# A change to a kernel

A Trainium2 kernel in raw Bass. Each change is traced through the code before it is run; then its result is given, and at the end why.

## The inputs

From the reference program:

~~~python
D_MODEL = 1024
BATCH = 1
SEQ = 512
DEPTH = 1
MEM_LEN = 256
HEAD_DIM = 64
ATTN_WIDTH = D_MODEL // 2
N_Q_HEADS = ATTN_WIDTH // HEAD_DIM
N_KV_HEADS = N_Q_HEADS // 4
Q_PER_KV = N_Q_HEADS // N_KV_HEADS
WINDOW = 128
BLOCK = 128
CONV_CH = D_MODEL // 4
CONV_WIDTH = 31
MEM_WIDTH = D_MODEL // 4
N_MEM_HEADS = MEM_WIDTH // HEAD_DIM
MIX_WIDTH = ATTN_WIDTH + CONV_CH + MEM_WIDTH
ROPE_THETA = 500000.0
ROPE_DIM = HEAD_DIM // 4
D_FF = 256 * math.ceil(8 * D_MODEL / 3 / 256)
EPS = 1e-6
Q_COLS = N_Q_HEADS * HEAD_DIM
KV_COLS = N_KV_HEADS * HEAD_DIM
GLU_COLS = 2 * CONV_CH
MQ_COLS = N_MEM_HEADS * HEAD_DIM
IN_COLS = Q_COLS + 2 * KV_COLS + GLU_COLS + MQ_COLS
SPLITS = [Q_COLS, Q_COLS + KV_COLS, Q_COLS + 2 * KV_COLS, Q_COLS + 2 * KV_COLS + GLU_COLS]
DEPTH_2 = 2
N_MIXERS = 2
N_HEADS = 16
N_KV_HEADS_2 = 4
GROUP = N_HEADS // N_KV_HEADS_2
IDX_HEADS = 8
IDX_DIM = 64
TOPK_MAX = 256
Q_BLOCK = 128
ROPE_THETA_2 = 10000.0
CONV_WIDTH_2 = 3
NORM_EPS = 1e-6
def setup_inputs(seed=0):
    out = dict(first_inputs(seed))
    for name, value in second_inputs(seed + 1).items():
        if name != "x":
            out[name + "_2"] = value
    return out
def setup_inputs(seed=0):
    import zlib
    import numpy as np
    out = dict(_drawn_inputs(seed))
    spreads = {}
    factors = {'g_q': 7.972,
     'g_k': 7.877,
     'sinks': 64.0,
     'b_dw': 3.859,
     'g_conv_ln': 2.918,
     'b_conv_ln': 8.0,
     'g_mem': 8.0,
     'g_mq': 8.0,
     'g_mk': 8.0,
     'norm1_g_2': 4.602,
     'norm2_g_2': 7.299,
     'attn_q_norm_g_2': 8.0,
     'attn_k_norm_g_2': 8.0,
     'idx_k_ln_g_2': 8.0,
     'idx_k_ln_b_2': 8.0}
    for name, (base, spread) in spreads.items():
        noise = np.random.default_rng([zlib.crc32(name.encode()), seed]).standard_normal(out[name].shape)
        drawn = base * np.exp(spread * noise) if base else spread * noise
        out[name] = __import__('jax').numpy.asarray(drawn.astype(out[name].dtype))
    for name, factor in factors.items():
        out[name] = (out[name] * factor).astype(out[name].dtype)
    return out
~~~

## The kernel

This version passes the check below. Parts that the changes do not touch are left out, as marked.

~~~python
from contextlib import ExitStack
import math
import numpy as np
import concourse.bass as bass
from concourse import mybir
ALU = mybir.AluOpType
ACT = mybir.ActivationFunctionType
F32 = mybir.dt.float32
F32R = mybir.dt.float32r
I32 = mybir.dt.int32
AX_X = mybir.AxisListType.X
P = 128
T = 512
D = 1024
KC = D // P
FF = 2816
FC = FF // P
M = 256
TT = T // P
# ... lines 20 to 26 stand in the diff
DOWN_JOBS = 4 * KC
ADA = 512
ADA_STEPS = 2 * 6 * D // ADA
ADA_PER_FFN = 8
CONV_A = 31
# ... lines 32 to 40 left out
NO_SINK = -3e38
# ... lines 42 to 59 left out
class Marks:
    def __init__(self, sem, keys):
        self.sem, self.keys, self.given = sem, list(keys), 0
        self.value = {k: n + 1 for n, k in enumerate(self.keys)}
        assert len(self.value) == len(self.keys)
    def at(self, key):
        assert self.keys[self.given] == key, (key, self.keys[self.given])
        self.given += 1
        return self.sem
def build(nc, A, out):
    ctx = ExitStack()
    with ctx:
        def sem(name):
            return ctx.enter_context(nc.semaphore(name))
        def keep(name, cols, dt=F32):
            return ctx.enter_context(nc.sbuf_tensor(name, [P, cols], dt))
        x = keep("x", KC * T)
        h_hi = keep("h_hi", KC * T, F32R)
        h_lo = keep("h_lo", KC * T, F32R)
# ... lines 79 to 85 left out
        ones = keep("ones", P)
# ... lines 87 to 90 left out
        flat = keep("flat", 3 * KC)
        tiny = keep("tiny", 2)
# ... lines 93 to 98 stand in the diff
            with ExitStack() as s:
                return [s.enter_context(nc.sbuf_tensor(n, [P, c], dt)) for n, c, dt in wanted]
        hid_hi, hid_lo = stage_memory([("hid_hi", FC * T, F32R), ("hid_lo", FC * T, F32R)])
        (matsA, memx, mh_hi, mh_lo, qA, kA, vA, mq, mk, mv, cosA, sinA, glu, conv, sig, smA, pA, pTA, qnA, hsA, hrA,
         ropA, zeroA) = stage_memory([
# ... lines 104 to 122 stand in the diff
            return t[:, k * width:(k + 1) * width]
        def col(name, n=0, count=1):
            at = COLS[name][0] + n
            return cols[:, at:at + count]
        def f32(ap):
            return ap.bitcast(F32)
# ... lines 129 to 135 stand in the diff
        for stage, count in (("ffn0", UP_JOBS + DOWN_JOBS), ("mixA", len(TILES_A)), ("outA", KC),
                             ("ffn1", UP_JOBS + DOWN_JOBS), ("mixB", len(TILES_B)), ("outB", KC),
# ... lines 138 to 140 left out
            at += count
        JOBS = at
# ... lines 143 to 149 stand in the diff
        w_lo_done = sem("w_lo_done")
        job_done = sem("job_done")
# ... lines 152 to 176 left out
        def has_norm(t):
            return t[:2] in ("kA", "qA", "mq", "mk", "kB", "qB", "ki")
        def has_rope(t):
# ... lines 180 to 187 stand in the diff
            for t in tiles:
# ... lines 189 to 204 stand in the diff
        u_negmax = Marks(sem("u_negmax"), UNITS)
        u_exp = Marks(sem("u_exp"), UNITS)
        u_inv = Marks(sem("u_inv"), UNITS)
        u_prob = Marks(sem("u_prob"), UNITS)
        u_turned = Marks(sem("u_turned"), UNITS)
# ... lines 210 to 217 stand in the diff
        i_sum = Marks(sem("i_sum"), IDX)
        TOPS = []
        for b in range(1, TT):
# ... lines 221 to 237 stand in the diff
            if n >= 0:
                eng.wait_ge(marks.sem, n + 1)
        block = ctx.enter_context(nc.Block())
        @block.sync
        def _(sp):
# ... lines 243 to 258 left out
            def project(stage, count):
                J = first_job[stage]
                with sp.Fori(0, count // 4) as i:
                    for s in range(4):
# ... lines 263 to 269 stand in the diff
            ffn(1)
            J = first_job["mixB"]
            for t, name in enumerate(TILES_B):
                width = KC * 8 if name == "wi" else WT
# ... lines 274 to 305 left out
        def _(pe):
# ... lines 307 to 363 left out
            def project(stage, r, ready_sem, ready, hi=h_hi, lo=h_lo):
                J = first_job[stage]
                with pe.Fori(0, KC // 4) as i:
                    for s in range(4):
# ... lines 368 to 371 left out
                        product(None, bank(s), [(weights(J + s, k), (chunk(hi, k), chunk(lo, k))) for k in range(KC)],
                                True, True)\
                            .then_inc(job_done, 1)
            def freed(tiles, m):
# ... lines 376 to 378 left out
                if is_token_major(t) or t == "ki" or t[0] == "g":
# ... lines 380 to 385 stand in the diff
                t, js = tiles[m], first_job[stage] + m
# ... lines 387 to 389 left out
                dest = bank(m % 4)
# ... lines 391 to 401 left out
                elif is_token_major(t):
                    width = 8 if t == "wi" else P
                    for q in range(TT):
                        mm = product(ready if q == 0 else None, dest[:, q * width:(q + 1) * width],
                                     [(moving(k, q * P, P), weights(js, k, width)) for k in range(KC)], True, True)
                else:
                    mm = product(ready, dest, [(weights(js, k), moving(k)) for k in range(KC)], True, True)
                mm.then_inc(job_done, 1)
# ... lines 410 to 445 stand in the diff
                U = UNITS.index(unit)
                after(pe, u_pt, unit)
                G = GROUPS.index((kind, j))
                if b == 0 and half == 0 and G >= 2:
                    after(pe, g_lo, GROUPS[G - 2])
                dest = bank(4 + G % 2)[half * HD:(half + 1) * HD, b * P:(b + 1) * P]
# ... lines 452 to 459 left out
            for m in range(len(TILES_A) + 2):
# ... lines 461 to 464 left out
                if m >= 2 and has_rope(TILES_A[m - 2]):
                    head_turn(TILES_A[m - 2], matsA, "pair_a", qnA)
                if m == 4:
# ... lines 468 to 481 stand in the diff
                if kind == "win":
# ... lines 483 to 488 left out
            def valuesA(unit):
                kind, j, b, half = unit
# ... lines 491 to 493 left out
                else:
                    vs = [mv[:, (j * MT + q) * P + half * HD:(j * MT + q) * P + (half + 1) * HD] for q in range(MT)]
# ... lines 496 to 501 stand in the diff
            ffn(1)
# ... lines 503 to 560 left out
        def _(act):
# ... lines 562 to 619 left out
            def tables(which, rop, sin, cos):
# ... lines 621 to 624 left out
                act.activation(cos[:, :], rop[:, T:2 * T], ACT.Sin, bias=tiny[:, 1:2], scale=-1.0)\
                    .then_inc(a_misc.at((which, "cos")), 1)
            def head_square(t, js, hs, src=None):
                n = h_sq.value[t] - 1
# ... lines 629 to 651 stand in the diff
                U = UNITS.index(unit)
                after(act, u_turned, unit)
                after_nth(act, u_out, U - 2)
                act.activation(pT[:, (U % 2) * width:(U % 2) * width + n], bank(2 + U % 2)[:, 0:n], ACT.Copy)\
                    .then_inc(u_pt.at(unit), 1)
            def group_high(kind, j, dest):
                G = GROUPS.index((kind, j))
# ... lines 659 to 678 stand in the diff
                act.activation(chunk(w_hi, j, WT), chunk(w_raw, j, WT), ACT.Copy).then_inc(w_hi_done, 1)
# ... lines 680 to 684 left out
            act.activation(qA[:, :], memx[:, :], ACT.Square).then_inc(a_misc.at("mem_sq"), 1)
            J = first_job["mixA"]
            for m in range(len(TILES_A) + 2):
                if m < len(TILES_A):
                    t = TILES_A[m]
# ... lines 690 to 695 stand in the diff
                        dest = vA[:, :] if t == "vA" else chunk(mv, int(t[2]), M)
                        act.activation(dest, bank(m % 4)[:, 0:W], ACT.Copy).then_inc(evac.at(t), 1)
                    elif t[0] == "g":
                        act.wait_ge(job_done, J + m + 1 + RING)
# ... lines 700 to 707 stand in the diff
                        .then_inc(a_misc.at("mem_std"), 1)
# ... lines 709 to 728 stand in the diff
            project("outA", 2)
# ... lines 730 to 734 left out
            for m in range(len(TILES_B) + 2):
                if m < len(TILES_B):
# ... lines 737 to 741 left out
                    elif t == "wi":
                        act.wait_ge(job_done, J + m + 1 + RING)
                        act.activation(wi[:, :], bank(m % 4)[:, 0:TT * 8], ACT.Copy, scale=WI_SCALE)\
                            .then_inc(evac.at(t), 1)
                    elif t[:2] == "vB":
                        act.wait_ge(job_done, J + m + 1 + RING)
# ... lines 748 to 759 stand in the diff
                    n = (b + 1) * P
                    for h in range(8):
                        I = IDX.index((b, h))
                        after(act, i_score, (b, h))
# ... lines 764 to 769 stand in the diff
            norm(5, modc[:, 6 * KC:7 * KC])
# ... lines 771 to 785 left out
        def _(dve):
# ... lines 787 to 898 left out
                dve.tensor_copy(two, one.bitcast(I32)).then_inc(did("pos"), 1)
# ... lines 900 to 910 left out
            def head_norm(t, js, gain, hr, dest, src=None, bias=None):
                W = M if t[:2] == "mk" else T
                after(dve, h_std, t)
                dve.reciprocal(hr[:, 0:W], hr[:, 0:W]).then_inc(h_rstd.at(t), 1)
                after(dve, h_rstd, t)
                if has_rope(t):
                    after_nth(dve, h_sin, h_rot.value[t] - 3)
                if bias is None:
                    dve.scalar_tensor_tensor(dest, bank(js % 4)[:, 0:W], gain, hr[:, 0:W], ALU.mult, ALU.mult)\
                        .then_inc(h_normed.at(t), 1)
                else:
                    dve.scalar_tensor_tensor(dest, src, gain, hr[:, 0:W], ALU.mult, ALU.mult)\
                        .then_inc(d_misc.at("ki_g"), 1)
                    after(dve, d_misc, "ki_g")
# ... lines 925 to 947 stand in the diff
                    dve.tensor_scalar(small[:, 4 + s:5 + s], small[:, s:s + 1], sink, -SCALE, ALU.max, ALU.mult)\
                        .then_inc(u_negmax.at(unit), 1)
                else:
                    dve.tensor_scalar(small[:, 4 + s:5 + s], small[:, s:s + 1], -SCALE, None, ALU.mult)\
# ... lines 952 to 958 stand in the diff
                dve.tensor_scalar(p[:, at:at + n], p[:, at:at + n], small[:, 12 + s:13 + s], None, ALU.mult)\
                    .then_inc(u_prob.at(unit), 1)
            def group_low(kind, j, dest):
                G = GROUPS.index((kind, j))
                after(dve, g_hi, (kind, j))
# ... lines 964 to 976 stand in the diff
            dve.memset(tiny[:, 1:2], math.pi / 2).then_inc(hid_done, 2)
# ... lines 978 to 999 left out
            dve.memset(glu[:, PAD_A + T:2 * PAD_A + T], 0.0)
# ... lines 1001 to 1018 stand in the diff
                    lead(J + m)
                    if t[0] == "a":
                        c = int(t[1])
                        after(dve, evac, f"g{c}")
# ... lines 1023 to 1032 stand in the diff
                    head_rope(t, qnA, ropA, sinA, cosA, kA[:, :] if t == "kA" else chunk(qA, int(t[2])))
                if m == 1:
                    after(dve, a_misc, "mem_sq")
                    dve.tensor_reduce(ssum[:, 0:M], qA[:, :].rearrange("p (k t) -> p t k", k=KC), AX_X, ALU.add)\
                        .then_inc(d_misc.at("mem_sum"), 1)
                if m == 6:
# ... lines 1039 to 1041 left out
                    for k in range(KC):
                        dve.scalar_tensor_tensor(chunk(memx, k, M), chunk(memx, k, M), col("g_mem", k), ssum[:, M:2 * M],
                                                 ALU.mult, ALU.mult).then_inc(d_misc.at(("mem", k)), 1)
                if m == 8:
# ... lines 1046 to 1078 stand in the diff
                      lambda kind, j: j if kind == "win" else 6 + j)
            project("outA", 2, whole)
# ... lines 1081 to 1123 left out
            for m in range(len(TILES_B) + 2):
                if m < len(TILES_B):
                    lead(J + m)
                if m == 1:
                    after(dve, p_misc, "ki_total")
                    dve.scalar_tensor_tensor(kraw[:, :], bank(6), -1.0 / HD, kraw[:, :], ALU.mult, ALU.add)\
                        .then_inc(d_misc.at("ki_ctr"), 1)
                if m == 2:
# ... lines 1132 to 1143 stand in the diff
                    t = TILES_B[m - 2]
                    whole_of = {"kB": kB, "qB": qB, "qi": qi}[t[:2]]
# ... lines 1146 to 1154 left out
                    take_top(3, range((m - 14) * 4, (m - 13) * 4))
            def maskB(unit):
# ... lines 1157 to 1168 stand in the diff
            gains(2, "n1_1", 7, 24)
# ... lines 1170 to 1213 left out
        for which, width, theta, n in ((2, 16, 500000.0, 0), (3, HD, 10000.0, 1)):
# ... lines 1215 to 1234 left out
def layout(v):
    a = {}
    mats, freq = matrices()
# ... lines 1238 to 1263 left out
    q, k, vv, u, mq = np.split(w, [512, 640, 768, 1280], axis=1)
# ... lines 1265 to 1271 stand in the diff
    w = g["attn_w_in_2"][0]
    q, k, vv, qi, ki, wi = np.split(w, [1024, 1280, 1536, 2048, 2112], axis=1)
# ... lines 1274 to 1297 left out
~~~

## The check

Each version is built for the chip and then run in the instruction-level simulator with its race detector on. The run must end, and the outputs must be finite and agree with the reference within bounds. A version can fail by a data race, a semaphore race, a deadlock, NaN or inf, wrong values, a read of memory that it has not written, or a refusal by the build. The simulator fills memory that was never written with NaN and refuses most reads of bytes that still belong to an earlier tile.

## Change 1, to the kernel above

~~~diff
--- before.py
+++ after.py
@@ -20,7 +20,7 @@
 MT = M // P
 HD = 64
 RING = 4
-LEAD = 2
+LEAD = 3
 WT = KC * P
 DOWN_CUTS = (0, 6, 12, 17, 22)
 UP_JOBS = 2 * FC
@@ -93,6 +93,8 @@
         sink8 = keep("sink8", 8)
         small = keep("small", 4 * 4)
         top8 = keep("top8", 8)
+        qstd = keep("qstd", 8 * 8)
+        qinv = keep("qinv", 8 * 8)
         wi = keep("wi", TT * 8)
         ps = ctx.enter_context(nc.psum_tensor("ps", [P, 8 * T], F32))
         def stage_memory(wanted):
@@ -104,19 +106,20 @@
             ("matsA", NMATS, F32), ("memx", KC * M, F32), ("mh_hi", KC * M, F32R), ("mh_lo", KC * M, F32R),
             ("qA", 4 * T, F32), ("kA", T, F32), ("vA", TT * P, F32), ("mq", 2 * T, F32), ("mk", 2 * M, F32),
             ("mv", 2 * MT * P, F32), ("cosA", T, F32), ("sinA", T, F32), ("glu", 2 * (PAD_A + T), F32),
-            ("conv", 2 * T, F32), ("sig", T, F32), ("smA", 2 * (M + 8), F32), ("pA", 3 * (M + 8), F32),
+            ("conv", 2 * T, F32), ("sig", T, F32), ("smA", 2 * (M + 8), F32), ("pA", 4 * (M + 8), F32),
             ("pTA", 2 * M, F32), ("qnA", 2 * T, F32), ("hsA", 2 * T, F32), ("hrA", T, F32), ("ropA", 2 * T, F32),
             ("zeroA", M, F32)])
         (matsB, qB, kB, vB, qi, ki, cosB, sinB, dmask, score, relu, smB, pB, pTB, qnB, hsB, hrB, ropB, kraw) = \
             stage_memory([
                 ("matsB", NMATS, F32), ("qB", 8 * T, F32), ("kB", 2 * T, F32), ("vB", TT * 2 * P, F32),
                 ("qi", 4 * T, F32), ("ki", T, F32), ("cosB", T, F32), ("sinB", T, F32), ("dmask", 9 * P, F32),
-                ("score", 9 * P, F32), ("relu", 2 * T, F32), ("smB", 2 * T, F32), ("pB", 3 * T, F32),
+                ("score", 9 * P, F32), ("relu", 2 * T, F32), ("smB", 2 * T, F32), ("pB", 4 * T, F32),
                 ("pTB", 2 * T, F32), ("qnB", 2 * T, F32), ("hsB", 2 * T, F32), ("hrB", T, F32), ("ropB", 2 * T, F32),
                 ("kraw", T, F32)])
         zc, c_sb, tap, y_hi, y_lo = stage_memory([
             ("zc", 2 * (PAD_B + T), F32), ("c_sb", 2 * T, F32), ("tap", 2 * T, F32), ("y_hi", KC * T, F32R),
             ("y_lo", KC * T, F32R)])
+        SCORE_BANKS = (0, 1, 6)
         def bank(n):
             return ps[:, n * T:(n + 1) * T]
         def chunk(t, k, width=T):
@@ -129,7 +132,7 @@
         UNITS_A = [("win", j, b, half) for j in range(4) for b in range(TT) for half in range(2)]
         UNITS_A += [("mem", j, b, half) for j in range(2) for b in range(TT) for half in range(2)]
         UNITS_B = [("dsa", j, b, half) for j in range(8) for b in range(TT) for half in range(2)]
-        TILES_A = ["vA", "kA", "qA0", "qA1", "qA2", "qA3", "g0", "a0", "g1", "a1", "mq0", "mq1",
+        TILES_A = ["g0", "a0", "g1", "a1", "vA", "kA", "qA0", "qA1", "qA2", "qA3", "mq0", "mq1",
                    "mk0", "mk1", "mv0", "mv1"]
         TILES_B = ["ki", "wi", "qi0", "qi1", "qi2", "qi3", "vB0", "vB1", "kB0", "kB1"] + [f"qB{t}" for t in range(8)]
         first_job, at = {}, 0
@@ -143,7 +146,7 @@
         WEIGHTS = {"outA": "w_out", "outB": "w_out_b", "outC": "w_out_c", "mixA": "w_mix", "mixB": "w_mix_b",
                    "mixC": "w_mix_c"}
         consts_in = sem("consts_in")
-        x_in = sem("x_in")
+        x_in = [sem(f"x_in{k}") for k in range(KC)]
         stage_in = sem("stage_in")
         w_in = [sem(f"w_in{s}") for s in range(RING)]
         w_hi_done = sem("w_hi_done")
@@ -180,8 +183,12 @@
             return t[:2] in ("kA", "qA", "kB", "qB", "ki", "qi")
         def is_token_major(t):
             return t[:2] in ("vA", "mv", "vB", "wi")
+        def is_query(t):
+            return t[:2] in ("qA", "mq", "qB")
         HEADS = [t for t in TILES_A + TILES_B if has_norm(t) or has_rope(t)]
-        NORMS = [t for t in HEADS if has_norm(t)]
+        NORMS = [t for t in HEADS if has_norm(t) and not is_query(t)]
+        SQUARES = [t for t in HEADS if has_norm(t)]
+        SCALED = [t for t in HEADS if is_query(t) or t[:2] == "qi"]
         ROPES = [t for t in HEADS if has_rope(t)]
         def in_step_order(tiles, late):
             keyed = []
@@ -189,16 +196,18 @@
                 lists = TILES_A if t in TILES_A else TILES_B
                 keyed.append((lists is TILES_B, lists.index(t) + (late if t == "ki" else 0), t))
             return [t for _, _, t in sorted(keyed, key=lambda k: k[:2])]
-        h_sq = Marks(sem("h_sq"), in_step_order(NORMS, 1.5))
-        h_sum = Marks(sem("h_sum"), in_step_order(NORMS, 1.5))
+        h_sq = Marks(sem("h_sq"), in_step_order(SQUARES, 1.5))
+        sq_read = Marks(sem("sq_read"), in_step_order(SQUARES, 1.5))
+        h_scaled = Marks(sem("h_scaled"), SCALED)
         h_std = Marks(sem("h_std"), in_step_order(NORMS, 1.5))
         h_rstd = Marks(sem("h_rstd"), in_step_order(NORMS, 1.5))
-        h_normed = Marks(sem("h_normed"), in_step_order(HEADS, 1.5))
+        h_normed = Marks(sem("h_normed"), in_step_order(NORMS, 1.5))
         h_rot = Marks(sem("h_rot"), in_step_order(ROPES, 1.5))
         h_sin = Marks(sem("h_sin"), in_step_order(ROPES, 1.5))
         h_roped = Marks(sem("h_roped"), in_step_order(ROPES, 1.5))
         evac = Marks(sem("evac"), [t for t in TILES_A + TILES_B if is_token_major(t) or t == "ki" or t[0] == "g"])
         glu_done = Marks(sem("glu_done"), ["a0", "a1"])
+        QUERIES = [t for t in TILES_A if is_query(t)], [t for t in TILES_B if is_query(t)]
         UNITS = UNITS_A + UNITS_B
         u_score = Marks(sem("u_score"), UNITS)
         u_masked = Marks(sem("u_masked"), UNITS)
@@ -210,8 +219,8 @@
         u_pt = Marks(sem("u_pt"), UNITS)
         u_out = Marks(sem("u_out"), UNITS)
         GROUPS = [("win", j) for j in range(4)] + [("mem", j) for j in range(2)] + [("dsa", j) for j in range(8)]
-        g_hi = Marks(sem("g_hi"), ["c0", "c1"] + GROUPS)
-        g_lo = Marks(sem("g_lo"), ["c0", "c1"] + GROUPS)
+        g_hi = Marks(sem("g_hi"), GROUPS[:1] + ["c0", "c1"] + GROUPS[1:])
+        g_lo = Marks(sem("g_lo"), GROUPS[:1] + ["c0", "c1"] + GROUPS[1:])
         IDX = [(b, h) for b in range(1, TT) for h in range(8)]
         i_score = Marks(sem("i_score"), IDX)
         i_relu = Marks(sem("i_relu"), IDX)
@@ -221,17 +230,19 @@
             TOPS += [(b, "tri")] + [(b, r, s) for r in range(ROUNDS) for s in ("max", "take")] + [(b, "mask")]
         top = Marks(sem("top"), TOPS)
         TAB = ["ang", "turns", "whole", "r1", "r2", "r3", "clamp"]
+        d_conv = Marks(sem("d_conv"), [(t, c) for t in range(CONV_A) for c in range(2)])
         d_misc = Marks(sem("d_misc"),
                        [("tabA", s) for s in ["pos"] + TAB] + ["mem_sum", "mem_rstd"] +
                        [("mem", k) for k in range(KC)] + ["mem_lo"] +
-                       [("conv", t, c) for t in range(CONV_A) for c in range(2)] +
-                       ["ctr0", "ctr1", "conv_rstd", "conv_n0", "conv_n1", "geff0", "geff1"] +
-                       [("tabB", s) for s in ["pos"] + TAB] + ["ki_ctr", "ki_g", "geff2", "geff3"])
+                       ["qinvA", "ctr0", "ctr1", "conv_rstd", "conv_n0", "conv_n1", "geff0", "geff1"] +
+                       [("tabB", s) for s in ["pos"] + TAB] + ["ki_ctr", "ki_g", "qinvB", "geff2", "geff3"])
         a_misc = Marks(sem("a_misc"),
-                       ["sink8", ("tabA", "sin"), ("tabA", "abs"), ("tabA", "cos"), "mem_sq", "mem_std", "mem_hi",
+                       ["sink8", ("tabA", "sin"), ("tabA", "abs"), ("tabA", "cos"), "mem_sq", "mem_std", "mem_hi", "stdA",
                         "conv_sq0", "conv_sq1", "conv_std", "conv_y0", "conv_y1",
-                        ("tabB", "sin"), ("tabB", "abs"), ("tabB", "cos")])
+                        ("tabB", "sin"), ("tabB", "abs"), ("tabB", "cos"), "stdB"])
         p_misc = Marks(sem("p_misc"), ["mem_total", "conv_total", "conv_var", "ki_total"])
+        def turned_of(t, qn):
+            return chunk(qn, (h_rot.value[t] - 1) % 2)
         def after(eng, marks, key):
             eng.wait_ge(marks.sem, marks.value[key])
         def after_nth(eng, marks, n):
@@ -263,7 +274,7 @@
                         load(J + s, i, 4, tile_of(WEIGHTS[stage], i * 4 + s))
             sp.dma_start(cols[:, :], A["cols"]).then_inc(consts_in, 16)
             for k in range(KC):
-                sp.dma_start(chunk(x, k), A["x"][k]).then_inc(x_in, 16)
+                sp.dma_start(chunk(x, k), A["x"][k]).then_inc(x_in[k], 16)
             ffn(0)
             project("mixA", len(TILES_A))
             project("outA", KC)
@@ -380,6 +391,8 @@
                     after(pe, evac, t)
                 elif t[0] == "a":
                     after(pe, glu_done, t)
+                elif is_query(t) or t[:2] == "qi":
+                    after(pe, h_scaled, t)
                 else:
                     after(pe, h_normed, t)
             def tile_job(tiles, stage, m, n_norm):
@@ -410,36 +423,53 @@
             def head_sum(t, mats):
                 after(pe, h_sq, t)
                 n = h_sq.value[t] - 1
-                after_nth(pe, h_std, n - 1)
+                hs = hsA if mats is matsA else hsB
+                if is_query(t):
+                    if t == "qB0":
+                        after(pe, h_std, "kB1")
+                    q = QUERIES[t[1] == "B"].index(t)
+                    for b in range(TT):
+                        at = q * 2 * TT + b * 2
+                        mm = pe.matmul(bank(4 if t[1] == "B" else 7)[:, at:at + 2],
+                                       hs[:, (n % 2) * T + b * P:(n % 2) * T + (b + 1) * P], mats[:, P:2 * P:HD],
+                                       start=True, stop=True)
+                    mm.then_inc(sq_read.at(t), 1)
+                    return
+                after_nth(pe, h_std, h_std.value[t] - 2)
                 W = M if t[:2] == "mk" else T
-                pe.matmul(bank(4)[:, 0:W], mats[:, P:2 * P], (hsA if mats is matsA else hsB)[:, (n % 2) * T:(n % 2) * T + W],
-                          start=True, stop=True).then_inc(h_sum.at(t), 1)
+                pe.matmul(bank(4)[:, 0:W], mats[:, P:2 * P], hs[:, (n % 2) * T:(n % 2) * T + W],
+                          start=True, stop=True).then_inc(sq_read.at(t), 1)
             def head_turn(t, mats, which, qn):
-                after(pe, h_normed, t)
+                after(pe, h_scaled if t in h_scaled.value else h_normed, t)
                 n = h_rot.value[t] - 1
                 after_nth(pe, h_sin, n - 1)
                 at = MATS[which][0]
                 pe.matmul(bank(5), mats[:, at:at + P], chunk(qn, n % 2), start=True, stop=True)\
                     .then_inc(h_rot.at(t), 1)
             def attention(units, sc, tr, pv):
-                for u in range(len(units) + 3):
+                for u in range(len(units) + 4):
                     if u < len(units):
                         sc(units[u])
-                    if 2 <= u < len(units) + 2:
-                        tr(units[u - 2])
-                    if u >= 3:
-                        pv(units[u - 3])
+                    if 3 <= u < len(units) + 3:
+                        tr(units[u - 3])
+                    if u >= 4:
+                        pv(units[u - 4])
+                    if units is UNITS_A and u == 3:
+                        conv_sums("conv_total", conv)
+                    if units is UNITS_A and u == 7:
+                        after(pe, a_misc, "conv_sq1")
+                        conv_sums("conv_var", hsA)
             def unit_score(unit, q, k, n):
                 U = UNITS.index(unit)
-                after_nth(pe, u_masked, U - 2)
-                pe.matmul(bank(U % 2)[:, 0:n], q, k, start=True, stop=True).then_inc(u_score.at(unit), 1)
+                after_nth(pe, u_masked, U - 3)
+                pe.matmul(bank(SCORE_BANKS[U % 3])[:, 0:n], q, k, start=True, stop=True).then_inc(u_score.at(unit), 1)
             def unit_turn(unit, p, width, mats, n):
                 U = UNITS.index(unit)
                 after(pe, u_prob, unit)
                 after_nth(pe, u_pt, U - 2)
                 for c in range(n // P):
                     mm = pe.transpose(bank(2 + U % 2)[:, c * P:(c + 1) * P],
-                                      p[:, (U % 3) * width + c * P:(U % 3) * width + (c + 1) * P], mats[:, 0:P])
+                                      p[:, (U % 4) * width + c * P:(U % 4) * width + (c + 1) * P], mats[:, 0:P])
                 mm.then_inc(u_turned.at(unit), 1)
             def unit_values(unit, pT, width, vs):
                 kind, j, b, half = unit
@@ -468,14 +498,12 @@
                     after(pe, d_misc, "mem_sum")
                     pe.matmul(bank(6)[:, 0:M], ones[:, :], ssum[:, 0:M], start=True, stop=True)\
                         .then_inc(p_misc.at("mem_total"), 1)
-            after(pe, d_misc, ("conv", CONV_A - 1, 1))
-            for c in range(2):
-                mm = pe.matmul(bank(6), ones[:, :], chunk(conv, c), start=c == 0, stop=c == 1)
-            mm.then_inc(p_misc.at("conv_total"), 1)
-            after(pe, a_misc, "conv_sq1")
-            for c in range(2):
-                mm = pe.matmul(bank(7), ones[:, :], chunk(hsA, c), start=c == 0, stop=c == 1)
-            mm.then_inc(p_misc.at("conv_var"), 1)
+            def conv_sums(what, src):
+                after(pe, d_conv, (CONV_A - 1, 1))
+                after(pe, a_misc, "stdA")
+                for c in range(2):
+                    mm = pe.matmul(bank(7), ones[:, :], chunk(src, c), start=c == 0, stop=c == 1)
+                mm.then_inc(p_misc.at(what), 1)
             def scoreA(unit):
                 kind, j, b, half = unit
                 rows = slice(half * HD, (half + 1) * HD)
@@ -496,6 +524,7 @@
                 unit_values(unit, pTA, M, vs)
             after(pe, h_roped, "qA3")
             after(pe, h_normed, "mk1")
+            after(pe, h_scaled, "mq1")
             after(pe, evac, "mv1")
             attention(UNITS_A, scoreA, turnA, valuesA)
             project("outA", 2, g_lo.sem, g_lo.value[("mem", 1)])
@@ -629,23 +658,36 @@
                 if src is None:
                     act.wait_ge(job_done, js + 1 + RING)
                 W = M if t[:2] == "mk" else T
-                after_nth(act, h_sum, n - 2)
+                after_nth(act, sq_read, n - 2)
                 act.activation(hs[:, (n % 2) * T:(n % 2) * T + W], bank(js % 4)[:, 0:W] if src is None else src,
                                ACT.Square).then_inc(h_sq.at(t), 1)
+            def head_scale(t, js, gain, dest):
+                if has_norm(t):
+                    after(act, h_sq, t)
+                else:
+                    act.wait_ge(job_done, js + 1 + RING)
+                if has_rope(t):
+                    after_nth(act, h_sin, h_rot.value[t] - 3)
+                    after_nth(act, h_rot, h_rot.value[t] - 3)
+                act.activation(dest, bank(js % 4), ACT.Copy, scale=gain).then_inc(h_scaled.at(t), 1)
+            def query_std(which, count):
+                after(act, sq_read, QUERIES[which == "B"][-1])
+                act.activation(qstd[:, 0:count], bank(4 if which == "B" else 7)[:, 0:count], ACT.Sqrt, bias=tiny[:, 0:1],
+                               scale=1.0 / HD).then_inc(a_misc.at("std" + which), 1)
             def head_std(t, hr):
                 n = h_sq.value[t] - 1
-                after(act, h_sum, t)
-                if n:
-                    after(act, h_normed, h_sq.keys[n - 1])
+                after(act, sq_read, t)
+                if h_std.value[t] > 1:
+                    after(act, h_normed, h_std.keys[h_std.value[t] - 2])
                 W = M if t[:2] == "mk" else T
                 act.activation(hr[:, 0:W], bank(4)[:, 0:W], ACT.Sqrt, bias=tiny[:, 0:1], scale=1.0 / HD)\
                     .then_inc(h_std.at(t), 1)
             def exp_unit(unit, sm, p, width, n):
                 U = UNITS.index(unit)
                 after(act, u_negmax, unit)
-                after_nth(act, u_turned, U - 3)
+                after_nth(act, u_turned, U - 4)
                 s = U % 4
-                act.activation(p[:, (U % 3) * width:(U % 3) * width + n], sm[:, (U % 2) * width:(U % 2) * width + n],
+                act.activation(p[:, (U % 4) * width:(U % 4) * width + n], sm[:, (U % 2) * width:(U % 2) * width + n],
                                ACT.Exp, bias=small[:, 4 + s:5 + s], scale=SCALE, accum_out=small[:, 8 + s:9 + s])\
                     .then_inc(u_exp.at(unit), 1)
             def keep_turned(unit, pT, width, n):
@@ -659,20 +701,22 @@
                 after(act, u_out, (kind, j, TT - 1, 1))
                 act.activation(chunk(h_hi, dest), bank(4 + G % 2), ACT.Copy).then_inc(g_hi.at((kind, j)), 1)
             def attention(units, sm, p, width, pT, pT_width, size, dest):
-                for u in range(len(units) + 4):
+                for u in range(len(units) + 5):
                     if u < len(units):
                         kind, j, b, half = units[u]
                         exp_unit(units[u], sm, p, width, size(units[u]) + (1 if kind == "win" else 0))
-                    if 2 <= u < len(units) + 2:
-                        keep_turned(units[u - 2], pT, pT_width, size(units[u - 2]))
-                    if u >= 4 and units[u - 4][2:] == (TT - 1, 1):
-                        kind, j = units[u - 4][:2]
+                    if 3 <= u < len(units) + 3:
+                        keep_turned(units[u - 3], pT, pT_width, size(units[u - 3]))
+                    if u >= 5 and units[u - 5][2:] == (TT - 1, 1):
+                        kind, j = units[u - 5][:2]
                         group_high(kind, j, dest(kind, j))
+                    if units is UNITS_A:
+                        conv_part(u)
             act.wait_ge(consts_in, 16)
             act.activation(c_act[:, :], col("c", 0, KC), ACT.Silu).then_inc(prep, 1)
             act.activation(sink8[:, :], col("sinks", 0, 8), ACT.Copy, scale=1.0 / SCALE).then_inc(a_misc.at("sink8"), 1)
-            act.wait_ge(x_in, 16 * KC)
             for j in range(KC):
+                act.wait_ge(x_in[j], 16)
                 square_x(0, j, j % 2)
             for j in range(LEAD):
                 act.wait_ge(w_in[j], 16)
@@ -690,6 +734,10 @@
                     lead(J + m)
                     if has_norm(t):
                         head_square(t, J + m, hsA)
+                    if t[:2] == "qA":
+                        head_scale(t, J + m, col("g_q"), turned_of(t, qnA))
+                    elif t[:2] == "mq":
+                        head_scale(t, J + m, col("g_mq"), chunk(mq, int(t[2])))
                     elif t[:2] in ("vA", "mv"):
                         act.wait_ge(job_done, J + m + 1 + RING)
                         W = T if t == "vA" else M
@@ -700,8 +748,10 @@
                         if t == "g1":
                             after(act, glu_done, "a0")
                         act.activation(sig[:, :], bank(m % 4), ACT.Sigmoid).then_inc(evac.at(t), 1)
-                if 1 <= m and m - 1 < len(TILES_A) and has_norm(TILES_A[m - 1]):
+                if 1 <= m and m - 1 < len(TILES_A) and TILES_A[m - 1] in h_std.value:
                     head_std(TILES_A[m - 1], hrA)
+                if m == 13:
+                    query_std("A", 8 * len(QUERIES[0]))
                 if m == 5:
                     after(act, p_misc, "mem_total")
                     act.activation(ssum[:, M:2 * M], bank(6)[:, 0:M], ACT.Sqrt, bias=tiny[:, 0:1], scale=1.0 / D)\
@@ -709,20 +759,24 @@
                 if m == 7:
                     after(act, d_misc, ("mem", KC - 1))
                     act.activation(mh_hi[:, :], memx[:, :], ACT.Copy).then_inc(a_misc.at("mem_hi"), 1)
-            for c in range(2):
-                after(act, d_misc, f"ctr{c}")
-                act.activation(chunk(hsA, c), chunk(conv, c), ACT.Square).then_inc(a_misc.at(f"conv_sq{c}"), 1)
-            after(act, p_misc, "conv_var")
-            act.activation(hrA[:, :], bank(7), ACT.Sqrt, bias=tiny[:, 0:1], scale=1.0 / (2 * P))\
-                .then_inc(a_misc.at("conv_std"), 1)
-            for c in range(2):
-                after(act, d_misc, f"conv_n{c}")
-                act.activation(chunk(conv, c), chunk(conv, c), ACT.Silu, bias=col("cln_b", c))\
-                    .then_inc(a_misc.at(f"conv_y{c}"), 1)
+            def conv_part(u):
+                if u == 5:
+                    for c in range(2):
+                        after(act, d_misc, f"ctr{c}")
+                        act.activation(chunk(hsA, c), chunk(conv, c), ACT.Square).then_inc(a_misc.at(f"conv_sq{c}"), 1)
+                if u == 8:
+                    after(act, p_misc, "conv_var")
+                    act.activation(hrA[:, :], bank(7), ACT.Sqrt, bias=tiny[:, 0:1], scale=1.0 / (2 * P))\
+                        .then_inc(a_misc.at("conv_std"), 1)
+                if u == 12:
+                    for c in range(2):
+                        after(act, d_misc, f"conv_n{c}")
+                        act.activation(chunk(conv, c), chunk(conv, c), ACT.Silu, bias=col("cln_b", c))\
+                            .then_inc(a_misc.at(f"conv_y{c}"), 1)
+                    for c in range(2):
+                        after(act, a_misc, f"conv_y{c}")
+                        act.activation(chunk(h_hi, 4 + c), chunk(conv, c), ACT.Copy).then_inc(g_hi.at(f"c{c}"), 1)
             act.wait_ge(job_done, J + len(TILES_A) + RING)
-            for c in range(2):
-                after(act, a_misc, f"conv_y{c}")
-                act.activation(chunk(h_hi, 4 + c), chunk(conv, c), ACT.Copy).then_inc(g_hi.at(f"c{c}"), 1)
             attention(UNITS_A, smA, pA, M + 8, pTA, M,
                       lambda u: P if u[0] == "win" and u[2] == 0 else 2 * P,
                       lambda kind, j: j if kind == "win" else 6 + j)
@@ -748,12 +802,16 @@
                         act.activation(chunk(vB, int(t[2])), bank(m % 4), ACT.Copy).then_inc(evac.at(t), 1)
                     elif has_norm(t):
                         head_square(t, J + m, hsB)
+                    if t[:2] == "qB":
+                        head_scale(t, J + m, col("g_q2"), turned_of(t, qnB))
+                    elif t[:2] == "qi":
+                        head_scale(t, J + m, 1.0, turned_of(t, qnB))
                 if m == 1:
                     after(act, d_misc, "ki_ctr")
                     head_square("ki", J, hsB, src=kraw[:, :])
                 if m == 2:
                     head_std("ki", hrB)
-                if 2 <= m <= len(TILES_B) and has_norm(TILES_B[m - 1]):
+                if 2 <= m <= len(TILES_B) and TILES_B[m - 1] in h_std.value:
                     head_std(TILES_B[m - 1], hrB)
                 if 8 <= m <= 10:
                     b = m - 7
@@ -764,6 +822,7 @@
                         after_nth(act, i_sum, I - 2)
                         act.activation(relu[:, (I % 2) * T:(I % 2) * T + n], bank(6 + I % 2)[:, 0:n], ACT.Relu)\
                             .then_inc(i_relu.at((b, h)), 1)
+            query_std("B", 8 * len(QUERIES[1]))
             attention(UNITS_B, smB, pB, T, pTB, T, lambda u: (u[2] + 1) * P, lambda kind, j: j)
             project("outB", 4)
             ffn(2, modc[:, 3 * KC:4 * KC])
@@ -925,23 +984,27 @@
                     dve.tensor_scalar(dest, dest, bias, None, ALU.add).then_inc(h_normed.at(t), 1)
             def head_rope(t, qn, rop, sin, cos, dest):
                 n = h_rot.value[t] - 1
-                after(dve, h_normed, t)
+                after(dve, h_scaled if t in h_scaled.value else h_normed, t)
                 after_nth(dve, h_roped, n - 1)
                 dve.tensor_tensor(chunk(rop, 0), chunk(qn, n % 2), cos[:, :], ALU.mult)
                 after(dve, h_rot, t)
                 dve.tensor_tensor(chunk(rop, 1), bank(5), sin[:, :], ALU.mult).then_inc(h_sin.at(t), 1)
                 after(dve, h_sin, t)
                 dve.tensor_tensor(dest, chunk(rop, 0), chunk(rop, 1), ALU.add).then_inc(h_roped.at(t), 1)
-            def turned_of(t, qn):
-                return chunk(qn, (h_rot.value[t] - 1) % 2)
-            def mask_unit(unit, sm, width, mask, n, sink):
+            def query_inverse(which, count):
+                after(dve, a_misc, "std" + which)
+                dve.reciprocal(qinv[:, 0:count], qstd[:, 0:count]).then_inc(d_misc.at("qinv" + which), 1)
+                after(dve, d_misc, "qinv" + which)
+            def mask_unit(unit, sm, width, mask, n, sink, tile):
                 U = UNITS.index(unit)
                 s, at = U % 4, (U % 2) * width
                 after(dve, u_score, unit)
                 after_nth(dve, u_exp, U - 2)
                 if sink is not None:
                     dve.tensor_copy(sm[:, at + n:at + n + 1], sink)
-                dve.tensor_tensor_reduce(sm[:, at:at + n], bank(U % 2)[:, 0:n], mask, 1.0, NO_SINK, ALU.add, ALU.max,
+                q = tile * 2 * TT + unit[2] * 2 + unit[3]
+                dve.tensor_tensor_reduce(sm[:, at:at + n], bank(SCORE_BANKS[U % 3])[:, 0:n], mask, qinv[:, q:q + 1],
+                                         NO_SINK, ALU.add, ALU.max,
                                          small[:, s:s + 1]).then_inc(u_masked.at(unit), 1)
                 after(dve, u_masked, unit)
                 if sink is not None:
@@ -952,7 +1015,7 @@
                         .then_inc(u_negmax.at(unit), 1)
             def weigh_unit(unit, p, width, n):
                 U = UNITS.index(unit)
-                s, at = U % 4, (U % 3) * width
+                s, at = U % 4, (U % 4) * width
                 after(dve, u_exp, unit)
                 dve.reciprocal(small[:, 12 + s:13 + s], small[:, 8 + s:9 + s]).then_inc(u_inv.at(unit), 1)
                 after(dve, u_inv, unit)
@@ -964,13 +1027,15 @@
                 dve.tensor_tensor(chunk(h_lo, dest), bank(4 + G % 2), f32(chunk(h_hi, dest)), ALU.subtract)\
                     .then_inc(g_lo.at((kind, j)), 1)
             def attention(units, mask, weigh, dest):
-                for u in range(len(units) + 5):
+                for u in range(len(units) + 6):
                     if u < len(units):
                         mask(units[u])
                     if 1 <= u < len(units) + 1:
                         weigh(units[u - 1])
-                    if u >= 5 and units[u - 5][2:] == (TT - 1, 1):
-                        kind, j = units[u - 5][:2]
+                    if units is UNITS_A:
+                        conv_part(u)
+                    if u >= 6 and units[u - 6][2:] == (TT - 1, 1):
+                        kind, j = units[u - 6][:2]
                         group_low(kind, j, dest(kind, j))
             dve.memset(ones[:, :], 1.0).then_inc(job_done, RING)
             dve.memset(tiny[:, 0:1], EPS).then_inc(w_lo_done, RING)
@@ -1001,18 +1066,18 @@
             dve.memset(zeroA[:, :], 0.0)
             after(dve, a_misc, ("tabA", "cos"))
             J = first_job["mixA"]
-            GAINS = {"kA": "g_k", "qA": "g_q", "mq": "g_mq", "mk": "g_mk"}
+            GAINS = {"kA": "g_k", "mk": "g_mk"}
             taps = [(t, c) for t in range(CONV_A) for c in range(2)]
             def conv_tap(t, c):
                 src = glu[:, c * (PAD_A + T) + t:c * (PAD_A + T) + t + T]
                 w = col("w_dw", c * CONV_A + t)
                 if t == 0:
                     dve.tensor_scalar(chunk(conv, c), src, w, col("b_dw", c), ALU.mult, ALU.add)\
-                        .then_inc(d_misc.at(("conv", t, c)), 1)
+                        .then_inc(d_conv.at((t, c)), 1)
                 else:
-                    after(dve, d_misc, ("conv", t - 1, c))
+                    after(dve, d_conv, (t - 1, c))
                     dve.scalar_tensor_tensor(chunk(conv, c), src, w, chunk(conv, c), ALU.mult, ALU.add)\
-                        .then_inc(d_misc.at(("conv", t, c)), 1)
+                        .then_inc(d_conv.at((t, c)), 1)
             for m in range(len(TILES_A) + 2):
                 if m < len(TILES_A):
                     t = TILES_A[m]
@@ -1023,10 +1088,9 @@
                         dve.wait_ge(job_done, J + m + 1 + RING)
                         dve.tensor_tensor(glu[:, c * (PAD_A + T) + PAD_A:(c + 1) * (PAD_A + T)], sig[:, :], bank(m % 4),
                                           ALU.mult).then_inc(glu_done.at(t), 1)
-                if m >= 1 and m - 1 < len(TILES_A) and has_norm(TILES_A[m - 1]):
+                if m >= 1 and m - 1 < len(TILES_A) and TILES_A[m - 1] in h_normed.value:
                     t = TILES_A[m - 1]
-                    dest = {"mq": lambda: chunk(mq, int(t[2])), "mk": lambda: chunk(mk, int(t[2]), M)}.get(
-                        t[:2], lambda: turned_of(t, qnA))()
+                    dest = chunk(mk, int(t[2]), M) if t[:2] == "mk" else turned_of(t, qnA)
                     head_norm(t, J + m - 1, col(GAINS[t[:2]]), hrA, dest)
                 if m >= 2 and has_rope(TILES_A[m - 2]):
                     t = TILES_A[m - 2]
@@ -1046,33 +1110,38 @@
                     after(dve, a_misc, "mem_hi")
                     dve.tensor_tensor(mh_lo[:, :], memx[:, :], f32(mh_hi[:, :]), ALU.subtract)\
                         .then_inc(d_misc.at("mem_lo"), 1)
-                if m == 10:
+                if m == 4:
                     after(dve, glu_done, "a1")
-                if m >= 10:
-                    for t, c in taps[(m - 10) * 8:(m - 9) * 8]:
+                if m >= 4:
+                    for t, c in taps[(m - 4) * 5:(m - 3) * 5]:
                         conv_tap(t, c)
-            after(dve, p_misc, "conv_total")
-            for c in range(2):
-                dve.scalar_tensor_tensor(chunk(conv, c), bank(6), -1.0 / (2 * P), chunk(conv, c), ALU.mult, ALU.add)\
-                    .then_inc(d_misc.at(f"ctr{c}"), 1)
-            after(dve, a_misc, "conv_std")
-            dve.reciprocal(hrA[:, :], hrA[:, :]).then_inc(d_misc.at("conv_rstd"), 1)
-            after(dve, d_misc, "conv_rstd")
-            for c in range(2):
-                dve.scalar_tensor_tensor(chunk(conv, c), chunk(conv, c), col("cln_g", c), hrA[:, :], ALU.mult, ALU.mult)\
-                    .then_inc(d_misc.at(f"conv_n{c}"), 1)
-            for c in range(2):
-                after(dve, g_hi, f"c{c}")
-                dve.tensor_tensor(chunk(h_lo, 4 + c), chunk(conv, c), f32(chunk(h_hi, 4 + c)), ALU.subtract)\
-                    .then_inc(g_lo.at(f"c{c}"), 1)
+            query_inverse("A", 8 * len(QUERIES[0]))
+            def conv_part(u):
+                if u == 4:
+                    after(dve, p_misc, "conv_total")
+                    for c in range(2):
+                        dve.scalar_tensor_tensor(chunk(conv, c), bank(7), -1.0 / (2 * P), chunk(conv, c), ALU.mult,
+                                                 ALU.add).then_inc(d_misc.at(f"ctr{c}"), 1)
+                if u == 10:
+                    after(dve, a_misc, "conv_std")
+                    dve.reciprocal(hrA[:, :], hrA[:, :]).then_inc(d_misc.at("conv_rstd"), 1)
+                    after(dve, d_misc, "conv_rstd")
+                    for c in range(2):
+                        dve.scalar_tensor_tensor(chunk(conv, c), chunk(conv, c), col("cln_g", c), hrA[:, :], ALU.mult,
+                                                 ALU.mult).then_inc(d_misc.at(f"conv_n{c}"), 1)
+                if u == 14:
+                    for c in range(2):
+                        after(dve, g_hi, f"c{c}")
+                        dve.tensor_tensor(chunk(h_lo, 4 + c), chunk(conv, c), f32(chunk(h_hi, 4 + c)), ALU.subtract)\
+                            .then_inc(g_lo.at(f"c{c}"), 1)
             def maskA(unit):
                 kind, j, b, half_ = unit
                 if kind == "win":
                     lo, n = (P, P) if b == 0 else (0, 2 * P)
                     at = MATS["mask"][0] + lo
-                    mask_unit(unit, smA, M + 8, matsA[:, at:at + n], n, sink8[:, j + 4 * half_:j + 4 * half_ + 1])
+                    mask_unit(unit, smA, M + 8, matsA[:, at:at + n], n, sink8[:, j + 4 * half_:j + 4 * half_ + 1], j)
                 else:
-                    mask_unit(unit, smA, M + 8, zeroA[:, :], M, None)
+                    mask_unit(unit, smA, M + 8, zeroA[:, :], M, None, 4 + j)
             after(dve, a_misc, "sink8")
             attention(UNITS_A, maskA,
                       lambda u: weigh_unit(u, pA, M + 8, P if u[0] == "win" and u[2] == 0 else 2 * P),
@@ -1132,12 +1201,8 @@
                     head_norm("ki", J, col("ln_g"), hrB, turned_of("ki", qnB), src=kraw[:, :], bias=col("ln_b"))
                 if 2 <= m <= len(TILES_B):
                     t = TILES_B[m - 1]
-                    if has_norm(t):
-                        head_norm(t, J + m - 1, col("g_k2" if t[0] == "k" else "g_q2"), hrB, turned_of(t, qnB))
-                    elif has_rope(t):
-                        dve.wait_ge(job_done, J + m + RING)
-                        after_nth(dve, h_sin, h_rot.value[t] - 3)
-                        dve.tensor_copy(turned_of(t, qnB), bank((J + m - 1) % 4)).then_inc(h_normed.at(t), 1)
+                    if t in h_normed.value:
+                        head_norm(t, J + m - 1, col("g_k2"), hrB, turned_of(t, qnB))
                 if m == 3:
                     head_rope("ki", qnB, ropB, sinB, cosB, ki[:, :])
                 if m >= 3 and has_rope(TILES_B[m - 2]):
@@ -1157,12 +1222,13 @@
                 _, j, b, half_ = unit
                 if b == 0:
                     at = MATS["mask"][0] + P
-                    mask_unit(unit, smB, T, matsB[:, at:at + P], P, None)
+                    mask_unit(unit, smB, T, matsB[:, at:at + P], P, None, j)
                 else:
                     if j == 0 and half_ == 0:
                         after(dve, top, (b, "mask"))
                     n = (b + 1) * P
-                    mask_unit(unit, smB, T, dmask[:, starts[b]:starts[b] + n], n, None)
+                    mask_unit(unit, smB, T, dmask[:, starts[b]:starts[b] + n], n, None, j)
+            query_inverse("B", 8 * len(QUERIES[1]))
             attention(UNITS_B, maskB, lambda u: weigh_unit(u, pB, T, (u[2] + 1) * P), lambda kind, j: j)
             project("outB", 4, modc[:, 2 * KC:3 * KC])
             ffn(2, geff[:, KC:2 * KC], modc[:, 3 * KC:4 * KC], modc[:, 5 * KC:6 * KC])
@@ -1265,7 +1331,7 @@
     order = [h for j in range(4) for h in (j, j + 4)]
     ua, ug = u[:, 0:2 * P], u[:, 2 * P:]
     q = heads_apart(q, 1, order)
-    w = np.concatenate([vv, k, q, ug[:, :P], ua[:, :P], ug[:, P:], ua[:, P:], mq, g["w_mem_kv"][0]], axis=1)
+    w = np.concatenate([ug[:, :P], ua[:, :P], ug[:, P:], ua[:, P:], vv, k, q, mq, g["w_mem_kv"][0]], axis=1)
     a["w_mix"] = tiles(w)
     w = g["w_out"][0]
     a["w_out"] = tiles(np.concatenate([heads_apart(w[:512], 0, order), w[512:]], axis=0))
~~~

### Trace

1. The hunks in order:
- `LEAD` 2→3, with ring of 4 weight slots.
- New `qstd`, `qinv` (64 columns each); `pA`/`pB` grow to 4 slots; `SCORE_BANKS = (0, 1, 6)`.
- `TILES_A` puts the glu tiles first; the `w_mix` layout changes to match.
- `x_in` becomes one semaphore per chunk.
- Mark lists: `SQUARES`, `SCALED`, `sq_read`, `h_scaled`; `h_normed`/`h_std` cover only non-queries; `g_hi`/`g_lo` reordered; `d_conv` split off; `qinvA/B`, `stdA/B` added.
- PE: `freed`, `head_sum` (banks 7 and 4 for query sums), `head_turn`, a deeper `attention`, `conv_sums` on bank 7 inside it.
- ACT: `head_scale`, `query_std`, `head_std`, 4-slot exp, `conv_part`.
- DVE: `query_inverse`, `qinv` as scale in `tensor_tensor_reduce`, `conv_part`, 5 conv taps per step, B's query norm and copy removed.

2. Layout: the new `w` is g0, a0, g1, a1, vv, k, q, mq, mem, which is the order of `TILES_A`. It matches.

3. Does `qinv` index the right head? `head_sum` writes columns `q*2*TT + b*2` (+half) with tokens on partitions, through `mats[:, P:2*P:HD]`, two columns. `mask_unit` reads `tile*2*TT + unit[2]*2 + unit[3]`, with tile j, 4+j or j. The largest A column is 5*8+7 = 47, and `query_std("A", 48)` covers it; B reaches 63 of 64. The factor per token commutes with rope. How the builder treats an AP as that scale is not printed.

4. Query sums in bank 7, stage A: `stdA` is the only reader, and `conv_sums` waits `after(pe, a_misc, "stdA")`. `conv_var` overwrites bank 7 after `conv_sq1`, which follows `ctr1`, DVE's last read. Every matmul has `start=True` and nothing accumulates across the two-column writes, so cleared bits harm nothing; the Trainium skill's PSUM page says `first_mm` clears bits, not data.

5. Does the conv work inside attention A hang? PE emits `conv_total` at u=3, DVE centres at u=4, ACT squares at u=5, PE sums at u=7, ACT takes std at u=8, DVE normalizes at u=10, ACT does y at u=12, DVE lows at u=14. DVE step 4 needs score 4, which PE issues at its step 4 after `conv_total`, whose waits (`d_conv`, `stdA`) precede attention on their engines. `group_high` for win0 on ACT is at u=12 (unit 7), before c0, c1 in `conv_part(12)`: order win0, c0, c1 as in `g_hi`. DVE has win0 at 13 and c at 14. The next group comes at 20 and 21. The order asserts hold.

6. Slots: `exp_unit` writes p[U%4] after `u_turned` U-4; bank SCORE_BANKS[U%3] is rewritten after `u_masked` U-3; `pT` and transpose banks keep their distance of 2. These distances fit.

7. Conv taps: 62 taps at 5 per step from m=4; the last go at m=16, inside m≤17. a1 is produced by DVE at m=3. The old wait at m=10 moves to m=4 with it.

8. Stage A head tiles: kA m=5, qA0 m=6, qA1 m=7. ACT at m=7 runs `head_scale(qA1)`, which waits `h_sin` of kA (rope index 0). DVE makes that at m=7 in `head_rope(kA)`. Before it, DVE's norm at m=7 is for tile 6 = qA0, not in `h_normed`, so nothing blocks. `head_norm(kA)` was at DVE m=6, fed by ACT's `head_std(kA)` at the end of ACT m=6. Stage A proceeds.

9. The same question for stage B, where two k tiles stand before the queries. `TILES_B`: ki 0, wi 1, qi0–3 at 2–5, vB0 6, vB1 7, kB0 8, kB1 9, qB0 10. The `h_rot` values are kA 1, qA0–3 2–5, ki 6, qi0–3 7–10, kB0 11, kB1 12, qB0 13.
For qi1 (value 8, ACT m=3) the wait is nth 5, so `h_sin` ≥ 6: ki, roped by DVE at m=3 after its norm at m=2. ACT's `head_std("ki")` is at m=2. This one moves.

10. ACT at m=10, t = qB0. Program order is `head_square("qB0")`, then `head_scale`, and only later `if 2 <= m <= len(TILES_B) and TILES_B[m - 1] in h_std.value: head_std(TILES_B[m - 1], hrB)`, which is `head_std(kB1)`. In `head_scale`, `after_nth(act, h_sin, h_rot.value[t] - 3)` has n = 10 and waits `h_sin` ≥ 11. That value is kB0's.

11. Who raises `h_sin` to 11? Only `head_rope(kB0)` on DVE, run for `TILES_B[m - 2]`, so at m=10. Ahead of it in DVE's m=10 body stands `if t in h_normed.value: head_norm(...)` with t = `TILES_B[9]` = kB1. `head_norm` begins with `after(dve, h_std, t)`, which is `h_std` of kB1. Its sole increment is ACT's `head_std(kB1)` at m=10, behind the blocked `head_scale(qB0)`.
So ACT waits for DVE's rope of kB0; DVE waits for ACT's std of kB1 before that rope. Both queues take their instructions in order (the Trainium skill's TensorE page gives ACT and DVE as strict FIFO), so neither can pass its wait.

12. Could another line open it? `h_sin` marks are given in order, and `at` asserts that order, so 11 cannot come from a different tile. Before the change the query norm sat on DVE one step later, after ACT's std, so ACT had no `h_sin` wait. PE cannot help: `head_sum(qB0)` itself waits `after(pe, h_std, "kB1")`, and no PE instruction gives `h_std` or `h_sin`.

13. Other places, briefly: bank 4 for B sums is read by `query_std("B")`, and the first dsa write there follows `u_pt`, after that ACT instruction. In bank 6 each block's relu reads precede that block's top-k work, but PE's wait before attention B lies in left-out lines. The body of `lead` is also left out; with ring 4, LEAD 3 needs job m-1 finished, which PE reaches without ACT step m.

14. Weighing: stage A is traced without a fault, and nothing seen there races or spoils values. The cycle in stage B at m=10 depends on no timing and is reached on every schedule before any output of attention B. The forecast is a deadlock between ACT and DVE over `h_sin` of kB0 and `h_std` of kB1.

Verdict before the run: it deadlocks (chance of passing: 4 in 100).

### Result

The version deadlocked.

~~~text
DeadlockException: Deadlock detected!
simulate(): machine quiescent with 30 timeline(s) still parked — deadlock:
  Core 0: DVE waits for ACT, ACT waits for DVE.
  The program has branches, so an instruction said to be still to come may never run.
  Core 0: DVE is stuck at I-9720 (Reciprocal, kernel.py:973): h_std (Sem146) is 5 and must be >= 6. ACT I-6815 (Activation, kernel.py:683) would add 1, but comes 3 instructions after I-6811, where ACT is stuck.
  Core 0: ACT is stuck at I-6811 (EventSemaphore, just before kernel.py:672): h_sin (Sem150) is 10 and must be >= 11. DVE I-9728 (TensorTensor, kernel.py:991) would add 1, but comes 5 instructions after I-9720, where DVE is stuck; 9 more instructions would add to it.
~~~

## Trying a fix

Steps 10 and 11 found it: DVE, at `h_std` 5, needs kB1's 6; ACT, at `h_sin` 10, needs kB0's 11. The early `head_scale` call set it off. Scaling must follow `head_std(kB1)`; placing it after the index block also frees the relus from that wait.

~~~diff
--- before.py
+++ after.py
@@ -803,8 +803,4 @@
                     elif has_norm(t):
                         head_square(t, J + m, hsB)
-                    if t[:2] == "qB":
-                        head_scale(t, J + m, col("g_q2"), turned_of(t, qnB))
-                    elif t[:2] == "qi":
-                        head_scale(t, J + m, 1.0, turned_of(t, qnB))
                 if m == 1:
                     after(act, d_misc, "ki_ctr")
@@ -823,4 +819,10 @@
                         act.activation(relu[:, (I % 2) * T:(I % 2) * T + n], bank(6 + I % 2)[:, 0:n], ACT.Relu)\
                             .then_inc(i_relu.at((b, h)), 1)
+                if m < len(TILES_B):
+                    t = TILES_B[m]
+                    if t[:2] == "qB":
+                        head_scale(t, J + m, col("g_q2"), turned_of(t, qnB))
+                    elif t[:2] == "qi":
+                        head_scale(t, J + m, 1.0, turned_of(t, qnB))
             query_std("B", 8 * len(QUERIES[1]))
             attention(UNITS_B, smB, pB, T, pTB, T, lambda u: (u[2] + 1) * P, lambda kind, j: j)
~~~

ACT now gives kB1's `h_std` and the relus of m=10 before it waits for kB0's `h_sin`, so DVE can norm kB1 and rope kB0. PE needs `h_scaled` of qB0 only for its turn and for reusing its bank, likely at steps 12 and 14. Mark orders and counts stay the same. The remaining risk is a hidden fault later: bank 6 as a score bank, or the `qinv` column as a scale. Neither looks wrong from the printed lines. Chance of passing: 84 in 100.

The patched version passed the check.

The pass confirms that the cycle is gone and that bank 6 and the `qinv` scale gave no failure in the simulator; it was not run on a chip. The patch cures it with every wait kept, but gives up scaling qB0 before the relus of m=10. "Scaling must follow" holds for the order kept on DVE. The PE steps 12 and 14 rest on left-out lines. Stage A keeps `head_scale` ahead of `head_std`, harmless with one k tile before the queries.

## Why change 1 failed

The rule comes from the code: an in-order queue cannot pass its own wait, so a wait on another engine has to stand behind whatever that engine needs first. Before the change the query norm and its reuse wait both sat on DVE. The Trainium skill's PSUM page calls the ScalarE and VectorE queues strict FIFO and its hang page names unsatisfiable semaphore waits as a cause, so a chip would hang too (not run).

The trace in hindsight. Steps 9 to 11 decided it, and they hold.

Step 4 says "Every matmul has `start=True`"; in `conv_sums` on the same bank it is `start=c == 0`, so the second matmul is `start=False`. The query-sum matmuls do all have it.

The first result confirms step 8 in that stage A did not stop: ACT and DVE had both reached stage B. The trace named no second fault, and none showed. Step 13 rested on left-out lines for `lead` and for PE's wait on bank 6; the pass of the patched version, which leaves those lines alone, shows no failure there in the simulator.

To carry over. When work moves from one in-order engine to another and brings a wait with it, such as one for the reuse of a buffer, work out which mark that wait names and check that its producer does not first need, directly or through another engine, an instruction placed later on the waiting engine. Run this at each change of tile kind, here two normed k tiles followed by the first query.
